# A change to a kernel

A Trainium2 kernel in raw Bass. Each change is traced through the code before it is run; then its result is given, and at the end why.

## The inputs

From the reference program:

~~~python
D_MODEL = 1024
BATCH = 1
SEQ = 512
DEPTH = 1
DEC_BATCH = 1
DEC_SEQ = 32
PAST_LEN = 1024
CHUNK = 64
Q_BLOCK = 128
ML_CHUNK = CHUNK
ML_HEADS = 4
ML_DK = 128
ML_DV = 128
SC_W = 512
CONV_W = 3
DA_HEADS = 4
DA_DQK = 64
DA_DV = 2 * DA_DQK
BR_W = 512
N_BRANCH = 3
D_FF = 2816
EPS = 1e-6
SPLIT_SIZES = (ML_HEADS * ML_DK, ML_HEADS * ML_DK, ML_HEADS * ML_DV, ML_HEADS * ML_DV, ML_HEADS, ML_HEADS,
               SC_W, SC_W, SC_W,
               DA_HEADS * 2 * DA_DQK, DA_HEADS * 2 * DA_DQK, DA_HEADS * DA_DV,
               N_BRANCH * D_MODEL)
IN_WIDTH = sum(SPLIT_SIZES)
kernel_name = "hybrid_mlstm_shortconv_diffattn_stream_step"
_drawn_inputs = setup_inputs
def setup_inputs(seed: int = 0) -> dict:
    key = jax.random.key(seed)
    ks = jax.random.split(key, 24)
    nrm = jax.random.normal
    f = jnp.float32
    return {
        "x_prompt": nrm(ks[0], (BATCH, SEQ, D_MODEL), f),
        "x_sample": nrm(ks[1], (DEC_BATCH, DEC_SEQ, D_MODEL), f),
        "cache_k": nrm(ks[2], (DEPTH, DEC_BATCH, PAST_LEN, DA_HEADS, 2 * DA_DQK), f),
        "cache_v": nrm(ks[3], (DEPTH, DEC_BATCH, PAST_LEN, DA_HEADS, DA_DV), f),
        "state_C": 0.1 * nrm(ks[4], (DEPTH, DEC_BATCH, ML_HEADS, ML_DK, ML_DV), f),
        "state_n": 0.1 * nrm(ks[5], (DEPTH, DEC_BATCH, ML_HEADS, ML_DK), f),
        "state_m": 0.5 * nrm(ks[6], (DEPTH, DEC_BATCH, ML_HEADS), f),
        "state_conv": nrm(ks[7], (DEPTH, DEC_BATCH, CONV_W - 1, SC_W), f),
        "state_ffn": nrm(ks[8], (DEPTH, DEC_BATCH, CONV_W - 1, 2 * D_FF), f),
        "norm1": 1.0 + 0.02 * nrm(ks[9], (DEPTH, D_MODEL), f),
        "w_in": nrm(ks[10], (DEPTH, D_MODEL, IN_WIDTH), f) * D_MODEL ** -0.5,
        "b_if": jnp.stack([0.1 * nrm(ks[11], (DEPTH, ML_HEADS), f),
                           3.0 + 0.1 * nrm(ks[12], (DEPTH, ML_HEADS), f)], axis=1),
        "ml_norm": 1.0 + 0.02 * nrm(ks[13], (DEPTH, ML_HEADS, ML_DV), f),
        "w_sc_conv": nrm(ks[14], (DEPTH, CONV_W, SC_W), f) * CONV_W ** -0.5,
        "da_lambda": 0.1 * nrm(ks[15], (DEPTH, 4, DA_DQK), f),
        "da_norm": 1.0 + 0.02 * nrm(ks[16], (DEPTH, DA_DV), f),
        "w_branch": nrm(ks[17], (DEPTH, N_BRANCH, BR_W, D_MODEL), f) * BR_W ** -0.5,
        "w_out": nrm(ks[18], (DEPTH, D_MODEL, D_MODEL), f) * D_MODEL ** -0.5,
        "norm2": 1.0 + 0.02 * nrm(ks[19], (DEPTH, D_MODEL), f),
        "w_up": nrm(ks[20], (DEPTH, D_MODEL, 2 * D_FF), f) * D_MODEL ** -0.5,
        "w_fconv": nrm(ks[21], (DEPTH, CONV_W, 2 * D_FF), f) * CONV_W ** -0.5,
        "w_down": nrm(ks[22], (DEPTH, D_FF, D_MODEL), f) * D_FF ** -0.5,
        "norm_f": 1.0 + 0.02 * nrm(ks[23], (D_MODEL,), f),
    }
def setup_inputs(seed=0):
    import zlib
    import numpy as np
    out = dict(_drawn_inputs(seed))
    spreads = {}
    factors = {'state_n': 3.988,
     'state_m': 3.271,
     'ml_norm': 8.0,
     'da_norm': 7.165,
     'norm2': 2.753,
     'norm_f': 2.909}
    for name, (base, spread) in spreads.items():
        noise = np.random.default_rng([zlib.crc32(name.encode()), seed]).standard_normal(out[name].shape)
        drawn = base * np.exp(spread * noise) if base else spread * noise
        out[name] = __import__('jax').numpy.asarray(drawn.astype(out[name].dtype))
    for name, factor in factors.items():
        out[name] = (out[name] * factor).astype(out[name].dtype)
    return out
~~~

## The kernel

This version passes the check below. Parts that the changes do not touch are left out, as marked.

~~~python
import concourse.bass as bass
from concourse import mybir
from contextlib import ExitStack
F32 = mybir.dt.float32
F32R = mybir.dt.float32r
ALU = mybir.AluOpType
ACT = mybir.ActivationFunctionType
AX = mybir.AxisListType
P = 128
DM = 1024
KD = DM // P
TP, TS, PAST = 512, 32, 1024
S0 = TP + 4
T = S0 + TS
HALF = T // 2
TILES = [(0, P), (P, P), (2 * P, P), (3 * P, P), (S0, TS)]
H = 4
BW = 512
DFF = 2816
JF = DFF // P
JU = 2 * JF
EPS = 1e-6
LAM_INIT = 0.2
NEG = -1e30
NRAW, NSPLIT = 2, 3
GROUP = KD * P
W_IN_AT = dict(mq=0, mk=512, mv=1024, mo=1536, sb=2056, sc=2568, sx=3080, dq=3592, dk=4104, dv=4616)
GATES_AT, BRANCH_AT = 2048, 5128
ML_ORDER = (4, 0, 1, 2, 3)
def streaming_encoder_step(nc, x_prompt, x_sample, cache_k, cache_v, state_C, state_n, state_m, state_conv,
# ... lines 31 to 35 left out
    def add(kind, *a):
        block_of[(kind, *a)] = len(block_of)
        ORDER.append((kind, a, block_of[(kind, *a)]))
    def unit(kind, *a):
        ORDER.append((kind, a, None))
# ... lines 41 to 78 left out
    fill = [("mo", 3)] + [(s, 0, j) for j in range(KD) for s in ("gt", "pr")]
# ... lines 80 to 111 left out
    BY_DVE = {"small", "xT", "tok", "gtr", "sx", "sb", "pr", "wo", "up", "dn", "state"}
    drained, count = {}, {"act": 0, "dve": 0}
    for kind, a, n in ORDER:
# ... lines 115 to 121 left out
        if kind in W_IN_AT or kind == "wo":
# ... lines 123 to 133 left out
    for kind, a, n in ORDER:
# ... lines 135 to 146 left out
    AHEAD = NSPLIT - 1
    tmp_slot, tmp_before, tmp_done, holder = {}, {}, {}, [None, None]
    def tmp_user(key, sem_name, value, slot=None):
        slot = (len(tmp_slot)) % 2 if slot is None else slot
        tmp_slot[key], tmp_before[key], tmp_done[key] = slot, holder[slot], (sem_name, value)
        holder[slot] = (sem_name, value)
    n_yl = 0
    for kind, a, n in ORDER:
        if kind in ("wo", "dn"):
# ... lines 156 to 159 left out
        elif kind in ("mo", "sb"):
# ... lines 161 to 171 left out
    with ctx:
        def sem(name):
            return ctx.enter_context(nc.semaphore(name))
        def up32(n):
            return (n + 31) // 32 * 32
        top = [up32(nc.sbuf_base)]
        def place(name, shape, at=None, dt=F32):
            size = 4
            for n in shape[1:]:
                size *= n
            here = top[0] if at is None else at
            if at is None:
                top[0] += up32(size)
                assert top[0] <= nc.sbuf_top, top[0] - nc.sbuf_top
            return nc.alloc_sbuf_tensor_at(name, shape, dt, offset=here)
        def span(floats):
            at = top[0]
            top[0] += up32(4 * floats)
            return at
        D = ctx.enter_context(nc.psum_tensor("D", [P, 4, 512], F32))
        X = ctx.enter_context(nc.psum_tensor("X", [P, 4, 512], F32))
        raw = place("raw", [P, NRAW, 2 * GROUP])
        w_h = place("w_h", [P, NSPLIT, GROUP], dt=F32R)
        w_l = place("w_l", [P, NSPLIT, GROUP], dt=F32R)
        xT = place("xT", [P, KD, T])
        H_AT = span(2 * KD * T)
        h_h = place("h_h", [P, KD, T], H_AT, F32R)
        h_l = place("h_l", [P, KD, T], H_AT + 4 * KD * T, F32R)
        tmp = place("tmp", [P, 2, T])
        ident = place("ident", [P, P])
        mean_w = place("mean_w", [P, P])
        causal = place("causal", [P, P])
        vec = place("vec", [P, 49])
        hist = place("hist", [P, 2, JU])
        fcw = place("fcw", [P, 3, JU])
        conv_last = place("conv_last", [P, 2, 2, 4])
        b_i, b_f, m_s = place("b_i", [H, 1]), place("b_f", [H, 1]), place("m_s", [H, 1])
        neg_lam = place("neg_lam", [P, 1])
        lam_e = place("lam_e", [P, 2])
        m_half = place("m_half", [P, 1])
        eps = place("eps", [P, 1])
# ... lines 213 to 222 left out
        M_AT, G_AT, K_AT = span(KD * T), span(KD * T), span(7360)
        Q_AT, DQ_AT, DK_AT, DV_AT, WORK_AT = span(4 * T), span(4 * T), span(4 * T), span(2560), span(2564)
        assert top[0] <= nc.sbuf_top, top[0] - nc.sbuf_top
        END_AT = top[0]
# ... lines 227 to 231 left out
        x_t = place("x_t", [P, 4, DM], K_AT)
        x_s = place("x_s", [TS, DM], G_AT)
        diag = place("diag", [P, 5, P], DK_AT + up32(4 * T))
        hn_x = place("hn_x", [P, 4, T], Q_AT)
        ssum = {1: place("ssum1", [P, T], DK_AT), 2: place("ssum2", [P, T], H_AT)}
        rstd = [place("rstd0", [P, T], DK_AT)[:], tmp[:, 1, :],
                place("rstd2", [P, T], H_AT + up32(4 * T))[:]]
        f_tmp = place("f_tmp", [P, 2, T], M_AT)
        k_out = place("k_out", [P, 5, 512], M_AT + 8 * T)
        sel = place("sel", [H, H, P], M_AT + 8 * T + 4 * 2560)
        rows_t = place("rows", [H, 8, T], G_AT)
        row = {nm: rows_t[:, i, :] for i, nm in enumerate(("lf", "ig", "cum", "m", "u", "g", "inter", "em"))}
        mkT = place("mkT", [P, 4, T], K_AT)
        mk_tok = place("mk_tok", [P, 5, H, P], K_AT + 16 * T)
        mv_tok = place("mv_tok", [P, 5, H, P + 1], K_AT + 16 * T + 4 * 2560)
        ml_junk = tmp[:, 0, :]
        mqT = place("mqT", [P, 4, T], Q_AT)
        dqT = place("dqT", [P, 4, T], DQ_AT)
        dkT = place("dkT", [P, 4, T], DK_AT)
# ... lines 251 to 266 left out
        A_AT = K_AT + up32(8 * (T + 2)) + 16 * T
# ... lines 268 to 280 left out
        FF_AT = M_AT + 8 * JF * T
        ups = place("ups", [P, 2, T + 2], FF_AT)
        acc = place("acc", [P, 2, 2, T], FF_AT + up32(8 * (T + 2)))
        ffn_last = place("ffn_last", [P, 2, 2, JU], FF_AT + up32(8 * (T + 2)) + 16 * T)
        assert FF_AT + up32(8 * (T + 2)) + 16 * T + 16 * JU <= END_AT
        Y_AT = H_AT + 2 * up32(4 * T)
        fst = place("fst", [P, 2, P], Y_AT)
        cst = place("cst", [16, P], Y_AT + 1024)
        yst = place("yst", [P, 4, DM], Y_AT + 1536)
        yst_s = place("yst_s", [TS, DM], Y_AT + 1536 + 16 * DM)
        assert Y_AT + 1536 + 20 * DM <= H_AT + 8 * KD * T
        sems = {}
        for nm in ("norm_mm sq_x rs_x diag_ready late_in acc_ready dense_done act_drained dve_drained small_in xs_in const_ready sq_done "
                   "sq_added rstd_ready rows_act rows_dve ml_scores ml_w ml_qi ml_pt ml_kw ml_num ml_c ml_rd ml_ssq "
                   "ml_rr ml_hn ml_ht ml_hm hl_dve hl_pool hn_dve hh_act wh_ready wl_ready part_used ck_in cv_in y_v y_h y_split yc_split "
                   "merged_v merged_h merged_split silu_done gh_ready gl_ready conv_done ck_tr ck_dve ck_act at_s at_mx at_exp at_wd at_tr at_wt at_o at_sq at_rr "
                   "at_on at_ot at_yc th_ready u_ready conv_kept merged_added hist_ready g_ready "
                   "lam_dve lam_act state_out y_out y_ready dve_chain act_chain pool_chain cst_ready yc_spare out_k out_v out_m out_C").split():
            sems[nm] = sem(nm)
        x_in = [sem(f"x_in{c}") for c in range(4)]
        raw_in = [sem(f"raw_in{i}") for i in range(NRAW)]
        S = sems
        def wait_drained(eng, n):
            e, v = drained[n]
            eng.wait_ge(S[e + "_drained"], v)
        def wait_tmp_free(eng, key):
            if tmp_before[key]:
                name, v = tmp_before[key]
                eng.wait_ge(S[name], v)
        def tmp_of(key):
            return tmp[:, tmp_slot[key], :]
        def dbuf(n):
            return D[:, 2 * (n % 2):2 * (n % 2) + 2, 0:HALF]
        def two(ap):
            return ap.rearrange("p (a b) -> p a b", a=2)
        def src_tok(name, j):
            return {"mk": mkT[:, j, :], "mv": f_tmp[:, j % 2, :], "dk": dkT[:, j, :], "dv": f_tmp[:, j % 2, :]}[name]
        def raw_view(g):
            item, k0, m, c0 = GROUPS[g]
            slot = raw[:, ITEMS.index(item) % NRAW, :]
            if item[0] == "if":
                return slot[:, 0:KD * 2 * H].rearrange("p (k f) -> p k f", k=KD)
            width = {"pr": 512, "dn": P}.get(item[0], 256)
            kc = {"pr": 4, "dn": 11}.get(item[0], KD)
            return slot[:, 0:kc * width].rearrange("p (k f) -> p k f", k=kc)[:, k0:k0 + m, c0:c0 + P]
        def split_view(w, g):
            m, f = GROUPS[g][2], 36 if GROUPS[g][0][0] == "if" else P
            return w[:, g % NSPLIT, 0:m * f].rearrange("p (k f) -> p k f", k=m)
        def wait_raw(eng, g):
            i = ITEMS.index(GROUPS[g][0])
            eng.wait_ge(raw_in[i % NRAW], 16 * (i // NRAW + 1))
        def wait_split_slot(eng, g):
            if g >= NSPLIT:
                name, v = group_used[g - NSPLIT]
                eng.wait_ge(S[name], v)
        def splits(n):
            return range(first_group[n] + AHEAD, first_group.get(n + 1, len(GROUPS)) + AHEAD)
        block = ctx.enter_context(nc.Block())
        @block.sync
        def _(sp):
            for c in range(4):
                sp.dma_start(x_t[:, c, :], x_prompt[0, P * c:P * c + P, :]).then_inc(x_in[c], 16)
            def small(dst, src):
                sp.dma_start(dst, src).then_inc(S["small_in"], 16)
            blocks = lambda ap: ap.rearrange("(j f) -> j f", f=P)
            for i, item in enumerate(ITEMS):
# ... lines 347 to 393 left out
            sp.wait_ge(S["state_out"], 64)
        @block.gpsimd
        def _(pool):
            g = nc.gpsimd
            chain = [0]
            def link(ins):
                chain[0] += 1
                ins.then_inc(S["pool_chain"], 1)
                pool.wait_ge(S["pool_chain"], chain[0])
            link(g.memset(ident[:], 0.0))
            g.affine_select(out=ident[:], in_=ident[:], compare_op=ALU.not_equal, fill=1.0, base=0,
                            pattern=[[-1, P]], channel_multiplier=1).then_inc(S["const_ready"], 1)
            g.memset(mean_w[:], 1.0 / DM).then_inc(S["const_ready"], 1)
            g.memset(xT[:, :, TP:S0], 0.0).then_inc(S["const_ready"], 1)
            link(g.memset(causal[:], 0.0))
            g.affine_select(out=causal[:], in_=causal[:], compare_op=ALU.is_ge, fill=NEG, base=0,
                            pattern=[[1, P]], channel_multiplier=-1).then_inc(S["const_ready"], 1)
            g.memset(eps[:], EPS).then_inc(S["const_ready"], 1)
            g.memset(m_half[:], -0.5).then_inc(S["const_ready"], 1)
            g.memset(C_p[:], 0.0).then_inc(S["const_ready"], 1)
            link(g.memset(sel[0:H], 0.0))
            g.affine_select(out=sel[0:H], in_=sel[0:H], compare_op=ALU.not_equal, fill=1.0, base=0,
                            pattern=[[-1, H], [0, P]], channel_multiplier=1).then_inc(S["const_ready"], 1)
            def rstd_small(x, scale, out, done):
                link(g.tensor_scalar(x, x, 1.0 / P, EPS, ALU.mult, ALU.add))
                link(g.tensor_tensor(x, x, m_half[0:x.shape[0], 0:1].to_broadcast(list(x.shape)), ALU.pow))
                g.tensor_tensor(out, x, scale, ALU.mult).then_inc(S[done], 1)
            def low_g(j):
                pool.wait_ge(S["gh_ready"], j + 1)
                g.tensor_tensor(g_l[:, j, :], acc[:, 0, j % 2, :], g_h[:, j, :].bitcast(F32), ALU.subtract)\
                    .then_inc(S["gl_ready"], 1)
            for kind, a, n in ORDER:
                if kind == "xT":
                    c, L = a[0], TILES[a[0]][1]
                    pool.wait_ge(S["sq_x"], c + 1)
                    s = ssx[0:L, c:c + 1]
                    link(g.tensor_scalar(s, s, 1.0 / DM, EPS, ALU.mult, ALU.add))
                    g.tensor_tensor(s, s, m_half[0:L, 0:1], ALU.pow).then_inc(S["rs_x"], 1)
                elif kind in ("wo", "dn"):
                    r = {"wo": 1, "dn": 2}[kind]
                    done = KD * (r - 1) + a[0]
                    pool.wait_ge(S["sq_done"], done + 1)
                    if a[0] == 0:
                        g.tensor_copy(ssum[r][:], tmp_of(("sq", r, 0))).then_inc(S["sq_added"], 1)
# ... lines 438 to 443 left out
                elif kind == "ml" and a[0] == 0:
                    u, c = a[1], ML_ORDER[a[1]]
                    L = TILES[c][1]
                    pool.wait_ge(S["ml_w"], u + 1)
                    if u >= 1:
                        pool.wait_ge(S["ml_num"], u)
                    wait_drained(pool, block_of[("tok", ("mk", 3))])
                    g.tensor_tensor(kw[0:L], mk_tok[0:L, c], w_ml[0:L, :, L - 1:L].to_broadcast([L, H, P]),
                                    ALU.mult).then_inc(S["ml_kw"], 1)
                elif kind == "ml" and a[0] == 1:
                    u, c = a[1], ML_ORDER[a[1]]
                    L = TILES[c][1]
                    pool.wait_ge(S["ml_ssq"], u + 1)
                    rstd_small(ssq[0:L, :], rden[0:L, :], rr[0:L, :], "ml_rr")
                    if c >= 3:
                        pool.wait_ge(S["ml_c"], u + 1)
                        Cn, oC, on_ = (C_p, p_C, p_n) if c == 3 else (C_s, s_C, s_n)
                        pool.dma_start(oC[0, 0].rearrange("h d e -> d h e"), Cn[:, :, 0:P]).then_inc(S["out_C"], 16)
                        pool.dma_start(on_[0, 0].rearrange("h d -> d h").unsqueeze(2), Cn[:, :, P:P + 1],
                                       allow_slow_non_contiguous=True)\
                            .then_inc(S["out_C"], 16)
                elif kind == "tok" and a[0] in (("dk", 3), ("dv", 3)):
                    wait_drained(pool, n)
                    tok, op, os, so = (k_out, p_k, s_k, "out_k") if a[0][0] == "dk" else \
                        (dv_tok[:].rearrange("p c h d -> p c (h d)"), p_v, s_v, "out_v")
                    pool.dma_start(op[0, 0].rearrange("(c p) h d -> p c (h d)", p=P), tok[:, 0:4, :])\
                        .then_inc(S[so], 16)
                    pool.dma_start(os[0, 0].rearrange("t h d -> t (h d)"), tok[0:TS, 4, :]).then_inc(S[so], 16)
                elif kind == "gtr":
                    pool.wait_ge(S["rows_dve"], 6)
                    pool.dma_start(p_m[0, 0].unsqueeze(1), row["m"][:, TP - 1:TP],
                                   allow_slow_non_contiguous=True).then_inc(S["out_m"], 16)
                    pool.dma_start(s_m[0, 0].unsqueeze(1), row["m"][:, T - 1:T],
                                   allow_slow_non_contiguous=True).then_inc(S["out_m"], 16)
                elif kind == "sx":
                    j = a[0]
                    pool.wait_ge(S["u_ready"], j + 1)
                    g.tensor_copy(conv_last[:, 0, :, j], u_c[:, j % 2, TP:TP + 2])
                    g.tensor_copy(conv_last[:, 1, :, j], u_c[:, j % 2, T:T + 2]).then_inc(S["conv_kept"], 1)
# ... lines 483 to 497 left out
                elif kind == "at" and a[0] == 3:
# ... lines 499 to 507 left out
                    link(g.tensor_copy(yh, src))
                    g.tensor_tensor(yl, src, yh.bitcast(F32), ALU.subtract).then_inc(S["yc_split"], 1)
                elif kind == "at" and a[0] == 0 and a[1] == 1:
                    for y in (yc_h, yc_l):
                        last = g.memset(y[:, :, TP:S0].bitcast(F32), 0.0)
                    last.then_inc(S["yc_spare"], 1)
                elif kind == "norm" and a[0] == 0:
                    for j in range(1, KD, 2):
                        pool.wait_ge(S["hh_act"], j + 1)
                        g.tensor_tensor(h_l[:, j, :], hn_x[:, j % 4, :], h_h[:, j, :].bitcast(F32), ALU.subtract)\
                            .then_inc(S["hl_pool"], 1)
                    g.memset(mv_tok[:, :, :, P:P + 1], 1.0).then_inc(S["const_ready"], 1)
                elif kind == "up":
                    j, part = a
# ... lines 522 to 543 left out
        def _(act):
            sc = nc.scalar
            chain = [0]
            def link(ins):
                chain[0] += 1
                ins.then_inc(S["act_chain"], 1)
                act.wait_ge(S["act_chain"], chain[0])
            act.dma_start(x_s[0:TS, :], x_sample[0]).then_inc(S["xs_in"], 16)
            for c, (_, L) in enumerate(TILES):
                act.wait_ge(x_in[c] if c < 4 else S["xs_in"], 16)
                if c >= 1:
                    act.wait_ge(S["sq_x"], c)
                sc.activation(tmp[0:L].rearrange("p a b -> p (a b)")[:, 0:DM], (x_t[:, c, :] if c < 4 else x_s[0:TS, :]),
                              ACT.Square, accum_out=ssx[0:L, c:c + 1]).then_inc(S["sq_x"], 1)
            def late(dst, src):
                act.dma_start(dst, src, allow_slow_non_contiguous=True).then_inc(S["late_in"], 16)
            late(b_i[:], b_if[0, 0].unsqueeze(1))
            late(b_f[:], b_if[0, 1].unsqueeze(1))
# ... lines 562 to 565 left out
            def split(g):
                wait_raw(act, g)
                wait_split_slot(act, g)
                src, dst = raw_view(g), split_view(w_h, g)
                if GROUPS[g][0][0] == "if":
                    sc.activation(dst[:, :, 0:H], src[:, :, 0:H], ACT.Copy)
                    sc.activation(dst[:, :, 32:36], src[:, :, H:2 * H], ACT.Copy).then_inc(S["wh_ready"], 1)
                else:
                    sc.activation(dst, src, ACT.Copy).then_inc(S["wh_ready"], 1)
            def high_g(j):
                act.wait_ge(S["g_ready"], j + 1)
                sc.activation(g_h[:, j, :], acc[:, 0, j % 2, :], ACT.Copy).then_inc(S["gh_ready"], 1)
            for g in range(AHEAD):
                split(g)
            def square_block(r, j, n):
                wait_drained(act, n)
                wait_tmp_free(act, ("sq", r, j))
                sc.activation(tmp_of(("sq", r, j)), xT[:, j, :], ACT.Square).then_inc(S["sq_done"], 1)
            for kind, a, n in ORDER:
# ... lines 585 to 756 left out
                elif kind == "up":
# ... lines 758 to 763 left out
                    sc.activation(acc[:, part, j % 2, :], ups[:, m % 2, 2:T + 2], ACT.Copy, scale=fcw[:, 2, jj:jj + 1])\
                        .then_inc(S["acc_ready"], 1)
                    if part == 1:
                        act.wait_ge(S["conv_done"], up_index[(j, 0)] + 1)
# ... lines 768 to 774 left out
                elif kind == "yT":
                    j = a[0]
                    act.wait_ge(S["dense_done"], n + 1)
                    b = 2 * (n % 2)
                    sc.activation(yst[:, :, P * j:P * j + P], D[:, b, :].rearrange("p (c f) -> p c f", c=4), ACT.Copy)
                    sc.activation(yst_s[0:TS, P * j:P * j + P], D[0:TS, b + 1, 0:P], ACT.Copy)\
                        .then_inc(S["act_drained"], 1)
        @block.vector
        def _(dve):
            v = nc.vector
            chain = [0]
            def link(ins):
                chain[0] += 1
                ins.then_inc(S["dve_chain"], 1)
                dve.wait_ge(S["dve_chain"], chain[0])
            def split(g):
# ... lines 791 to 793 left out
                if GROUPS[g][0][0] == "if":
# ... lines 795 to 798 left out
                    v.tensor_tensor(lo[:, :, 32:36], src[:, :, H:2 * H], hi[:, :, 32:36].bitcast(F32),
                                    ALU.subtract).then_inc(S["wl_ready"], 1)
                else:
                    dve.wait_ge(S["wh_ready"], g + 1)
                    v.tensor_tensor(lo, src, hi.bitcast(F32), ALU.subtract).then_inc(S["wl_ready"], 1)
            def combine(u, p0, p1):
                s = psum_p[:, u % 2, :]
                dve.wait_ge(S["at_exp"], u + 2)
                if u == 0:
                    dve.wait_ge(S["lam_dve"], 3)
                link(v.reciprocal(rsum[:, u % 4, :], s))
                link(v.scalar_tensor_tensor(out=kap[:], in0=s[:, 0:1], scalar=rsum[:, u % 4, 1:2], in1=neg_lam[:],
                                            op0=ALU.mult, op1=ALU.mult))
                v.scalar_tensor_tensor(out=p0, in0=p1, scalar=kap[:], in1=p0, op0=ALU.mult, op1=ALU.add)\
                    .then_inc(S["at_wd"], 1)
            for kind, a, n in ORDER:
# ... lines 815 to 819 left out
                if kind == "small":
                    v.memset(rstd[0][:, TP:S0], 0.0)
                    dve.wait_ge(S["dense_done"], n + 1)
                    link(v.tensor_copy(vec[:], D[:, b, 0:49]))
                    link(v.tensor_scalar(vec[:, 44:48], vec[:, 44:48], 0.5, None, ALU.mult))
                    link(v.tensor_scalar(vec[:, 48:49], vec[:, 48:49], 1.0 - LAM_INIT, None, ALU.mult))
                    v.tensor_copy(hist[:].rearrange("p a b -> p (a b)"), D[:, b, 49:49 + 2 * JU])
                    v.tensor_copy(fcw[:].rearrange("p a b -> p (a b)"), D[:, b + 1, 0:3 * JU])\
                        .then_inc(S["dve_drained"], 1)
                elif kind == "lam":
                    dve.wait_ge(S["late_in"], 6 * 16)
                    link(v.tensor_tensor(lam_p[:], lam_t[:, :, 0, :], lam_t[:, :, 1, :], ALU.mult))
                    v.reduce_sum(lam_e[:], lam_p[:], axis=AX.X).then_inc(S["lam_dve"], 2)
                    dve.wait_ge(S["lam_act"], 1)
                    link(v.tensor_scalar(neg_lam[:], lam_e[:, 1:2], -LAM_INIT, None, ALU.add))
                    v.tensor_tensor(neg_lam[:], neg_lam[:], lam_e[:, 0:1], ALU.subtract).then_inc(S["lam_dve"], 1)
                elif kind == "xT":
                    dve.wait_ge(S["dense_done"], n + 1)
                    c, (col, L) = a[0], TILES[a[0]]
                    v.tensor_copy(xT[:, :, col:col + L].rearrange("p (a j) t -> p a j t", a=2),
                                  D[:, b:b + 2, :].rearrange("p a (j t) -> p a j t", j=4)[:, :, :, 0:L])\
                        .then_inc(S["dve_drained"], 1)
                    dve.wait_ge(S["rs_x"], c + 1)
                    v.tensor_scalar(diag[0:L, c, 0:L], ident[0:L, 0:L], ssx[0:L, c:c + 1], None, ALU.mult)\
                        .then_inc(S["diag_ready"], 1)
                elif kind == "rstd":
                    for g in range(AHEAD):
# ... lines 847 to 849 left out
                    def low(j):
                        dve.wait_ge(S["hh_act"], j + 1)
                        v.tensor_tensor(h_l[:, j, :], hn_x[:, j % 4, :], h_h[:, j, :].bitcast(F32), ALU.subtract)\
                            .then_inc(S["hl_dve"], 1)
# ... lines 854 to 861 left out
                elif kind == "norm" and a[0] == 2:
                    wait_drained(dve, n)
                    for j in range(KD):
                        v.scalar_tensor_tensor(out=xT[:, j, :], in0=xT[:, j, :],
                                               scalar=vec[:, 2 * KD + j:2 * KD + j + 1],
                                               in1=rstd[2], op0=ALU.mult, op1=ALU.mult).then_inc(S["y_ready"], 1)
                elif kind == "if":
                    wait_drained(dve, n)
                    v.tensor_scalar(row["lf"], row["lf"], b_f[:], None, ALU.add).then_inc(S["rows_dve"], 1)
                    link(v.memset(row["em"], 1.0))
                    for col, _ in TILES:
                        last = v.memset(row["em"][:, col:col + 1], 0.0)
                    last.then_inc(S["rows_dve"], 1)
                elif kind == "rows" and a[0] == 1:
                    dve.wait_ge(S["rows_act"], 1)
                    dve.wait_ge(S["rows_dve"], 2)
                    v.scalar_tensor_tensor(out=row["lf"], in0=row["lf"], scalar=0.0, in1=row["g"], op0=ALU.min,
                                           op1=ALU.subtract).then_inc(S["rows_dve"], 1)
                    dve.wait_ge(S["rows_dve"], 3)
                    v.tensor_tensor_scan(row["cum"], row["em"], row["lf"], 0.0, ALU.mult, ALU.add)
                    v.memset(row["m"][:, TP:S0], 0.0)
                    v.tensor_tensor_scan(row["m"][:, 0:TP], row["lf"][:, 0:TP], row["ig"][:, 0:TP], 0.0,
                                         ALU.add, ALU.max).then_inc(S["rows_dve"], 2)
                    v.tensor_tensor_scan(row["m"][:, S0:T], row["lf"][:, S0:T], row["ig"][:, S0:T], m_s[:],
                                         ALU.add, ALU.max).then_inc(S["rows_dve"], 1)
                    dve.wait_ge(S["rows_dve"], 6)
                    v.tensor_tensor(row["g"], row["ig"], row["cum"], ALU.subtract)
                    v.tensor_tensor(row["u"], row["cum"], row["m"], ALU.subtract).then_inc(S["rows_dve"], 1)
                elif kind == "tok":
                    name, j = a[0]
                    dve.wait_ge(S["dense_done"], n + 1)
                    if name == "dv" or name == "mv":
                        dst = (mv_tok if name == "mv" else dv_tok)[:, :, j, 0:P]
                    elif name == "mk":
                        dst = mk_tok[:, :, j, :]
                    else:
                        dst = k_out[:, :, P * j:P * j + P]
                    v.tensor_copy(dst[:, 0:4, :], D[:, b, :].rearrange("p (c f) -> p c f", c=4))
                    v.tensor_copy(dst[0:TS, 4, :], D[0:TS, b + 1, 0:P]).then_inc(S["dve_drained"], 1)
                elif kind == "gtr":
                    dve.wait_ge(S["dense_done"], n + 1)
                    for t, s in ((gT, 0), (emT, 1)):
                        v.tensor_copy(t[:, 0:4, :], D[:, b + s, 0:16].rearrange("p (c h) -> p c h", c=4))
                        last = v.tensor_copy(t[0:TS, 4, :], D[0:TS, b + s, 16:20])
                    last.then_inc(S["dve_drained"], 1)
                elif kind == "ml":
                    stage, u = a
                    c = ML_ORDER[u]
                    col, L = TILES[c]
                    C = C_p if c < 4 else C_s
                    if stage == 0:
                        dve.wait_ge(S["ml_scores"], u + 1)
                        if u >= 1:
                            dve.wait_ge(S["ml_ht"], u)
                        inter = X[:, 2, :].rearrange("p (h t) -> p h t", h=H)
                        v.tensor_tensor(qi[:, :, 0:L], mqT[:, :, col:col + L], inter[:, :, 0:L], ALU.mult)
                        v.tensor_copy(il[:], inter[:, :, L - 1]).then_inc(S["ml_qi"], 1)
                        dve.wait_ge(S["ml_w"], u + 1)
                        scores = X[:, 1, :].rearrange("p (h t) -> p h t", h=H)
# ... lines 921 to 946 left out
                elif kind == "sample":
                    c = a[0]
                    dve.wait_ge(S["at_s"], c + 1)
                    v.tensor_reduce(nmax[:, 0, c:c + 1], X[:].rearrange("p a b -> p (a b)")[:, 0:1056], AX.X, ALU.max,
                                    negate=True).then_inc(S["at_mx"], 1)
                    if c == 1:
                        combine(0, prob[:, 0, :], prob[:, 1, :])
# ... lines 954 to 973 left out
                elif kind == "sx":
                    j = a[0]
                    dve.wait_ge(S["dense_done"], n + 1)
                    wait_drained(dve, block_of[("sc", j)])
                    u = u_c[:, j % 2, :]
# ... lines 979 to 981 left out
                    v.tensor_tensor(two(u[:, 2:T + 2]), dbuf(n), two(scb[:, j, :]), ALU.mult)\
                        .then_inc(S["dve_drained"], 1)
                    wait_drained(dve, n)
                    link(v.tensor_copy(u[:, S0:S0 + 2], vec[:, 36:44].rearrange("p (r j) -> p r j", r=2)[:, :, j]))
# ... lines 986 to 992 left out
                elif kind == "sb":
                    dve.wait_ge(S["dense_done"], n + 1)
                    wait_tmp_free(dve, ("sb", a[0]))
                    v.tensor_tensor(two(tmp_of(("sb", a[0]))), dbuf(n), two(scb[:, a[0], :]), ALU.mult)\
                        .then_inc(S["dve_drained"], 1)
                elif kind == "pr":
                    br, j = a
# ... lines 1000 to 1061 left out
        def _(pe):
            t = nc.tensor
            def product(n, x_h, x_l, wait_k=None):
                gs, kx = range(first_group[n], first_group[n + 1]), 0
                kall = sum(GROUPS[g][2] for g in gs)
                for g in gs:
# ... lines 1068 to 1070 left out
                    for k in range(GROUPS[g][2]):
# ... lines 1072 to 1078 left out
                        kx += 1
                    last.then_inc(S["dense_done" if g == gs[-1] else "part_used"], 1)
            def wait_h(r):
                def wait(k):
                    if r == 0:
                        pe.wait_ge(S[("hl_dve", "hl_pool")[k % 2]], k // 2 + 1)
                    else:
                        if k == KD - 2:
                            pe.wait_ge(S["sq_added"], KD)
                            mean_square(1, X, 0).then_inc(S["norm_mm"], 1)
                        pe.wait_ge(S["hl_dve"], KD // 2 + k + 1)
                return wait
            def mean_square(r, out, b):
                for half in range(2):
                    last = t.matmul(out[:, b + half, 0:HALF], mean_w[:], ssum[r][:, HALF * half:HALF * half + HALF],
                                    start=True, stop=True)
                return last
            for kind, a, n in ORDER:
# ... lines 1097 to 1099 left out
                if kind == "small":
                    pe.wait_ge(S["small_in"], 10 * 16)
                    t.transpose(D[:, b, 0:49], small_a[0:49, :], ident[0:49, 0:49])
                    t.transpose(D[:, b, 49:49 + 2 * JU], small_b[0:2 * JU, :], ident[0:2 * JU, 0:2 * JU])
                    t.transpose(D[:, b + 1, 0:66], small_c[0:66, 0, :], ident[0:66, 0:66])
                    t.transpose(D[:, b + 1, 66:132], small_c[0:66, 1, :], ident[0:66, 0:66])\
                        .then_inc(S["dense_done"], 1)
                elif kind == "xT":
                    c, L = a[0], TILES[a[0]][1]
                    if c == 0:
                        pe.wait_ge(S["const_ready"], 8)
                    pe.wait_ge(x_in[c] if c < 4 else S["xs_in"], 16)
                    src = x_t[:, c, :] if c < 4 else x_s[0:TS, :]
                    for j in range(KD):
                        last = t.transpose(D[:, b + j // 4, P * (j % 4):P * (j % 4) + L], src[:, P * j:P * j + P],
                                           ident[0:L, 0:L])
                    last.then_inc(S["dense_done"], 1)
                elif kind == "rstd":
                    for c, (_, L) in enumerate(TILES):
                        pe.wait_ge(S["diag_ready"], c + 1)
                        last = t.matmul(D[:, b + c // 4, P * (c % 4):P * (c % 4) + L], mean_w[0:L, :],
                                        diag[0:L, c, 0:L], start=True, stop=True)
                    last.then_inc(S["dense_done"], 1)
                elif kind == "norm":
                    if n is not None:
                        pe.wait_ge(S["sq_added"], 2 * KD)
                        mean_square(2, D, b).then_inc(S["dense_done"], 1)
                elif kind == "if":
                    product(n, h_h, h_l, wait_h(0))
# ... lines 1129 to 1145 left out
                elif kind == "tok":
# ... lines 1147 to 1149 left out
                    for c in range(4):
                        t.transpose(D[:, b, P * c:P * c + P], src[:, P * c:P * c + P], ident[:])
                    t.transpose(D[0:TS, b + 1, 0:P], src[:, S0:T], ident[:]).then_inc(S["dense_done"], 1)
                elif kind == "gtr":
                    pe.wait_ge(S["rows_act"], 2)
                    for s, nm in enumerate(("g", "em")):
                        for c, (col, L) in enumerate(TILES):
                            last = t.transpose(D[0:L, b + s, H * c:H * c + H], row[nm][:, col:col + L], ident[0:H, 0:H])
                    last.then_inc(S["dense_done"], 1)
                elif kind == "ml":
                    stage, u = a
                    c = ML_ORDER[u]
                    col, L = TILES[c]
                    C = C_p if c < 4 else C_s
                    hs = range(H)
                    if stage == 0:
                        if u == 0:
                            wait_drained(pe, block_of[("mq", 3)])
                        else:
                            pe.wait_ge(S["ml_c"], u)
                        lw = X[0:L, 0, :].rearrange("p (h t) -> p h t", h=H)[:, :, 0:L]
                        t.matmul(lw, ident[0:L, 0:L], causal[0:L, 0:L].unsqueeze(1).to_broadcast([L, H, L]),
                                 start=True, stop=False, skip_group_check=True)
                        for h in hs:
                            t.matmul(X[0:L, 0, P * h:P * h + L], sel[0:H, h, 0:L], row["u"][:, col:col + L],
                                     start=False, stop=h == H - 1, skip_group_check=True)
                        for h in hs:
                            t.matmul(X[0:L, 1, P * h:P * h + L], mkT[:, h, col:col + L], mqT[:, h, col:col + L],
                                     start=True, stop=True)
                        for h in hs:
                            last = t.matmul(X[:, 2, P * h:P * h + L], sel[0:H, h, :], row["inter"][:, col:col + L],
                                            start=True, stop=True)
                        last.then_inc(S["ml_scores"], 1)
                    elif stage == 1:
                        if u >= 1:
                            pe.wait_ge(S["ml_hm"], u)
                        pe.wait_ge(S["ml_pt"], u + 1)
                        pe.wait_ge(S["ml_qi"], u + 1)
                        pe.wait_ge(S["ml_kw"], u + 1)
                        if u == 0:
                            wait_drained(pe, block_of[("tok", ("mv", 3))])
                            pe.wait_ge(S["const_ready"], 9)
                        for h in hs:
                            o = X[0:L, h // 2, 129 * (h % 2):129 * (h % 2) + 129]
# ... lines 1194 to 1235 left out
                elif kind == "at":
                    stage, u = a
                    h, i = (u - 1) // 4, (u - 1) % 4
                    nk = P * (i + 1)
                    if stage == 0:
                        pe.wait_ge(S["at_exp"], u + 1)
                        if u == 1:
                            pe.wait_ge(S["at_wt"], 1)
                        for c in range(2):
                            d = slice(64 * c, 64 * c + 64)
                            t.matmul(X[:, c, 0:nk], dqT[d, h, P * i:P * i + P], dkT[d, h, 0:nk],
                                     start=True, stop=False, skip_group_check=True)
                            last = t.matmul(X[:, c, nk - 64:nk], causal[64:65, :], mean_w[64:65, 0:64], start=False,
                                            stop=True, skip_group_check=True)
                        last.then_inc(S["at_s"], 1)
                    elif stage == 1:
                        pe.wait_ge(S["at_wd"], u + 1)
                        if u == 0:
                            for kb in range(8):
                                t.transpose(X[:, kb // 4, P * (kb % 4):P * (kb % 4) + P], prob[:, 0, P * kb:P * kb + P],
                                            ident[:])
                            last = t.transpose(X[0:TS, 2, 0:P], prob[:, 0, PAST:PAST + TS], ident[:])
# ... lines 1258 to 1282 left out
                    else:
                        pe.wait_ge(S["at_on"], u + 1)
                        pe.wait_ge(S["at_wt"], min(u + 2, 17) if u else 1)
                        t.transpose(X[:, 2, 0:P], on[:, u % 2, :], ident[:]).then_inc(S["at_ot"], 1)
                elif kind == "state":
                    pe.wait_ge(S["hist_ready"], JU)
# ... lines 1289 to 1291 left out
                    t.transpose(D[0:16, b + 1, 0:P], conv_last[:].rearrange("p s r j -> p (s r j)"), ident[:])\
                        .then_inc(S["dense_done"], 1)
                elif kind == "yT":
                    j = a[0]
                    pe.wait_ge(S["y_ready"], j + 1)
                    for c in range(4):
                        t.transpose(D[:, b, P * c:P * c + P], xT[:, j, P * c:P * c + P], ident[:])
                    t.transpose(D[0:TS, b + 1, 0:P], xT[:, j, S0:T], ident[:]).then_inc(S["dense_done"], 1)
_INS = ["x_prompt", "x_sample", "cache_k", "cache_v", "state_C", "state_n", "state_m", "state_conv", "state_ffn",
        "norm1", "w_in", "b_if", "ml_norm", "w_sc_conv", "da_lambda", "da_norm", "w_branch", "w_out", "norm2",
        "w_up", "w_fconv", "w_down", "norm_f"]
_OUTS = [(1, TP, DM), (1, TS, DM),
# ... lines 1304 to 1307 left out
def kernel(**inputs):
# ... lines 1309 to 1313 left out
    for name in _INS:
        a = _np.ascontiguousarray(inputs[name])
        arrays[f"in_{name}"] = a
        args.append(nc.dram_tensor(f"in_{name}", a.shape, mybir.dt.from_np(a.dtype), kind="ExternalInput").ap())
    for i, shape in enumerate(_OUTS):
        args.append(nc.dram_tensor(f"out_{i}", shape, F32, kind="ExternalOutput").ap())
# ... lines 1320 to 1323 left out
~~~

## The check

Each version is built for the chip and then run in the instruction-level simulator with its race detector on. The run must end, and the outputs must be finite and agree with the reference within bounds. A version can fail by a data race, a semaphore race, a deadlock, NaN or inf, wrong values, a read of memory that it has not written, or a refusal by the build. The simulator fills memory that was never written with NaN and refuses most reads of bytes that still belong to an earlier tile. The race detector takes semaphore waits and drains, with what follows from them, as order. Queue order serves between TensorE's matmuls and transposes, except in the row-tile case below; on another engine it does not order a compute instruction's write after an earlier compute instruction's read, whatever the distance. It also counts as data races, when nothing orders them, two engines on one PSUM bank and 32-partition quadrant, reads included; two matmuls from different row tiles of one tiling mode into one bank and quadrant; and two Pool instructions in which different Q7 cores both read or both write the same 16 partitions, the cores being counted from each operand's start partition. A wait on an engine's compute instruction covers its earlier compute instructions. Most reads of SBUF or PSUM bytes last written under another tensor's name are refused, padding included.

## Change 1, to the kernel above

~~~diff
--- before.py
+++ after.py
@@ -197,10 +197,13 @@
         H_AT = span(2 * KD * T)
         h_h = place("h_h", [P, KD, T], H_AT, F32R)
         h_l = place("h_l", [P, KD, T], H_AT + 4 * KD * T, F32R)
+        TMP_AT = top[0]
         tmp = place("tmp", [P, 2, T])
-        ident = place("ident", [P, P])
-        mean_w = place("mean_w", [P, P])
-        causal = place("causal", [P, P])
+        ident_r = place("ident", [P, P], dt=F32R)
+        mean_r = place("mean_w", [P, P], dt=F32R)
+        causal = place("causal", [P, P], dt=F32R)
+        ident, mean_w = ident_r[:].bitcast(F32), mean_r[:].bitcast(F32)
+        sel = place("sel", [36, H])
         vec = place("vec", [P, 49])
         hist = place("hist", [P, 2, JU])
         fcw = place("fcw", [P, 3, JU])
@@ -238,7 +241,9 @@
                 place("rstd2", [P, T], H_AT + up32(4 * T))[:]]
         f_tmp = place("f_tmp", [P, 2, T], M_AT)
         k_out = place("k_out", [P, 5, 512], M_AT + 8 * T)
-        sel = place("sel", [H, H, P], M_AT + 8 * T + 4 * 2560)
+        ui = place("ui", [36, 2, T], G_AT, F32R)
+        bd_u = place("bd_u", [36, H, P], M_AT + 8 * T + 4 * 2560, F32R)
+        bd_i = place("bd_i", [36, H, P], TMP_AT + up32(4 * T), F32R)
         rows_t = place("rows", [H, 8, T], G_AT)
         row = {nm: rows_t[:, i, :] for i, nm in enumerate(("lf", "ig", "cum", "m", "u", "g", "inter", "em"))}
         mkT = place("mkT", [P, 4, T], K_AT)
@@ -290,7 +295,7 @@
         yst_s = place("yst_s", [TS, DM], Y_AT + 1536 + 16 * DM)
         assert Y_AT + 1536 + 20 * DM <= H_AT + 8 * KD * T
         sems = {}
-        for nm in ("norm_mm sq_x rs_x diag_ready late_in acc_ready dense_done act_drained dve_drained small_in xs_in const_ready sq_done "
+        for nm in ("ui_ready bd_ready norm_mm sq_x rs_x diag_ready late_in acc_ready dense_done act_drained dve_drained small_in xs_in const_ready sq_done "
                    "sq_added rstd_ready rows_act rows_dve ml_scores ml_w ml_qi ml_pt ml_kw ml_num ml_c ml_rd ml_ssq "
                    "ml_rr ml_hn ml_ht ml_hm hl_dve hl_pool hn_dve hh_act wh_ready wl_ready part_used ck_in cv_in y_v y_h y_split yc_split "
                    "merged_v merged_h merged_split silu_done gh_ready gl_ready conv_done ck_tr ck_dve ck_act at_s at_mx at_exp at_wd at_tr at_wt at_o at_sq at_rr "
@@ -400,20 +405,29 @@
                 chain[0] += 1
                 ins.then_inc(S["pool_chain"], 1)
                 pool.wait_ge(S["pool_chain"], chain[0])
-            link(g.memset(ident[:], 0.0))
-            g.affine_select(out=ident[:], in_=ident[:], compare_op=ALU.not_equal, fill=1.0, base=0,
+            link(g.memset(ident, 0.0))
+            g.affine_select(out=ident_r[:], in_=ident_r[:], compare_op=ALU.not_equal, fill=1.0, base=0,
                             pattern=[[-1, P]], channel_multiplier=1).then_inc(S["const_ready"], 1)
-            g.memset(mean_w[:], 1.0 / DM).then_inc(S["const_ready"], 1)
+            g.memset(mean_w, 1.0 / DM).then_inc(S["const_ready"], 1)
             g.memset(xT[:, :, TP:S0], 0.0).then_inc(S["const_ready"], 1)
-            link(g.memset(causal[:], 0.0))
+            link(g.memset(causal[:].bitcast(F32), 0.0))
             g.affine_select(out=causal[:], in_=causal[:], compare_op=ALU.is_ge, fill=NEG, base=0,
                             pattern=[[1, P]], channel_multiplier=-1).then_inc(S["const_ready"], 1)
             g.memset(eps[:], EPS).then_inc(S["const_ready"], 1)
             g.memset(m_half[:], -0.5).then_inc(S["const_ready"], 1)
             g.memset(C_p[:], 0.0).then_inc(S["const_ready"], 1)
-            link(g.memset(sel[0:H], 0.0))
-            g.affine_select(out=sel[0:H], in_=sel[0:H], compare_op=ALU.not_equal, fill=1.0, base=0,
-                            pattern=[[-1, H], [0, P]], channel_multiplier=1).then_inc(S["const_ready"], 1)
+            link(g.memset(sel[:], 0.0))
+            g.affine_select(out=sel[0:H], in_=sel[0:H], compare_op=ALU.not_equal, fill=float(DM), base=0,
+                            pattern=[[-1, H]], channel_multiplier=1).then_inc(S["const_ready"], 1)
+            def block_diagonal(u):
+                col, L = TILES[ML_ORDER[u]]
+                if u >= 1:
+                    pool.wait_ge(S["ml_scores"], u)
+                for i, out in enumerate((bd_u, bd_i)):
+                    last = g.tensor_tensor(out[:, :, 0:L],
+                                           ui[:, i, col:col + L].bitcast(F32).unsqueeze(1).to_broadcast([36, H, L]),
+                                           sel[:].unsqueeze(2).to_broadcast([36, H, L]), ALU.mult)
+                last.then_inc(S["bd_ready"], 1)
             def rstd_small(x, scale, out, done):
                 link(g.tensor_scalar(x, x, 1.0 / P, EPS, ALU.mult, ALU.add))
                 link(g.tensor_tensor(x, x, m_half[0:x.shape[0], 0:1].to_broadcast(list(x.shape)), ALU.pow))
@@ -453,6 +467,8 @@
                 elif kind == "ml" and a[0] == 1:
                     u, c = a[1], ML_ORDER[a[1]]
                     L = TILES[c][1]
+                    if u < 4:
+                        block_diagonal(u + 1)
                     pool.wait_ge(S["ml_ssq"], u + 1)
                     rstd_small(ssq[0:L, :], rden[0:L, :], rr[0:L, :], "ml_rr")
                     if c >= 3:
@@ -470,6 +486,8 @@
                         .then_inc(S[so], 16)
                     pool.dma_start(os[0, 0].rearrange("t h d -> t (h d)"), tok[0:TS, 4, :]).then_inc(S[so], 16)
                 elif kind == "gtr":
+                    pool.wait_ge(S["ui_ready"], 1)
+                    block_diagonal(0)
                     pool.wait_ge(S["rows_dve"], 6)
                     pool.dma_start(p_m[0, 0].unsqueeze(1), row["m"][:, TP - 1:TP],
                                    allow_slow_non_contiguous=True).then_inc(S["out_m"], 16)
@@ -868,6 +886,7 @@
                 elif kind == "if":
                     wait_drained(dve, n)
                     v.tensor_scalar(row["lf"], row["lf"], b_f[:], None, ALU.add).then_inc(S["rows_dve"], 1)
+                    v.memset(row["inter"][:, TP:S0], 0.0)
                     link(v.memset(row["em"], 1.0))
                     for col, _ in TILES:
                         last = v.memset(row["em"][:, col:col + 1], 0.0)
@@ -887,6 +906,16 @@
                     dve.wait_ge(S["rows_dve"], 6)
                     v.tensor_tensor(row["g"], row["ig"], row["cum"], ALU.subtract)
                     v.tensor_tensor(row["u"], row["cum"], row["m"], ALU.subtract).then_inc(S["rows_dve"], 1)
+                    dve.wait_ge(S["rows_dve"], 7)
+                    v.memset(ui[:].bitcast(F32), 0.0)
+                elif kind == "rows" and a[0] == 2:
+                    dve.wait_ge(S["rows_act"], 2)
+                    v.tensor_copy(sel[32:36], sel[0:H])
+                    v.tensor_copy(ui[0:H, 0, :], row["u"])
+                    link(v.tensor_copy(ui[0:H, 1, :], row["inter"]))
+                    for i, nm in enumerate(("u", "inter")):
+                        last = v.tensor_tensor(ui[32:36, i, :], row[nm], ui[0:H, i, :].bitcast(F32), ALU.subtract)
+                    last.then_inc(S["ui_ready"], 1)
                 elif kind == "tok":
                     name, j = a[0]
                     dve.wait_ge(S["dense_done"], n + 1)
@@ -1167,19 +1196,17 @@
                             wait_drained(pe, block_of[("mq", 3)])
                         else:
                             pe.wait_ge(S["ml_c"], u)
-                        lw = X[0:L, 0, :].rearrange("p (h t) -> p h t", h=H)[:, :, 0:L]
-                        t.matmul(lw, ident[0:L, 0:L], causal[0:L, 0:L].unsqueeze(1).to_broadcast([L, H, L]),
+                        pe.wait_ge(S["bd_ready"], u + 1)
+                        lw, inter = (X[:, i, :].rearrange("p (h t) -> p h t", h=H)[:, :, 0:L] for i in (0, 2))
+                        t.matmul(lw[0:L], ident_r[0:L, 0:L], causal[0:L, 0:L].unsqueeze(1).to_broadcast([L, H, L]),
                                  start=True, stop=False, skip_group_check=True)
-                        for h in hs:
-                            t.matmul(X[0:L, 0, P * h:P * h + L], sel[0:H, h, 0:L], row["u"][:, col:col + L],
-                                     start=False, stop=h == H - 1, skip_group_check=True)
+                        t.matmul(lw[0:L], mean_r[0:36, 0:L], bd_u[:, :, 0:L], start=False, stop=True,
+                                 skip_group_check=True)
                         for h in hs:
                             t.matmul(X[0:L, 1, P * h:P * h + L], mkT[:, h, col:col + L], mqT[:, h, col:col + L],
                                      start=True, stop=True)
-                        for h in hs:
-                            last = t.matmul(X[:, 2, P * h:P * h + L], sel[0:H, h, :], row["inter"][:, col:col + L],
-                                            start=True, stop=True)
-                        last.then_inc(S["ml_scores"], 1)
+                        t.matmul(inter, mean_r[0:36, :], bd_i[:, :, 0:L], start=True, stop=True)\
+                            .then_inc(S["ml_scores"], 1)
                     elif stage == 1:
                         if u >= 1:
                             pe.wait_ge(S["ml_hm"], u)
@@ -1245,7 +1272,7 @@
                             d = slice(64 * c, 64 * c + 64)
                             t.matmul(X[:, c, 0:nk], dqT[d, h, P * i:P * i + P], dkT[d, h, 0:nk],
                                      start=True, stop=False, skip_group_check=True)
-                            last = t.matmul(X[:, c, nk - 64:nk], causal[64:65, :], mean_w[64:65, 0:64], start=False,
+                            last = t.matmul(X[:, c, nk - 64:nk], causal[64:65, :], mean_r[64:65, 0:64], start=False,
                                             stop=True, skip_group_check=True)
                         last.then_inc(S["at_s"], 1)
                     elif stage == 1:
~~~

### Trace

**Step 1. The hunks.**
- Placement: `TMP_AT`; `ident_r`, `mean_r` and `causal` become F32R; `ident` and `mean_w` become F32 bitcasts; `sel` [36, H] gets its own place.
- `ui` [36, 2, T] over `rows_t` at `G_AT`; `bd_u` where the old `sel` stood; `bd_i` over `tmp` slot 1.
- Semaphores `ui_ready`, `bd_ready`.
- Pool: constants through the new views, `sel` filled with 1024, `block_diagonal(u)`.
- Pool `ml` stage 1 and `gtr`: calls of it.
- DVE `if`: memset of the `inter` gap. DVE `rows` 1: wait 7, memset of `ui`. DVE `rows` 2: new branch.
- PE `ml` stage 0: X banks 0 and 2, wait on `bd_ready`. PE `at`: mask operand F32R.

**Step 2. Places and bytes.** T = 548, so a row is 2192 B. `tmp` is 4384 B. `bd_i` starts at up32(2192) = 2208 and takes 4·128·4 = 2048 B, ending at 4256 < 4384. Slot 1 starts at 2192, so slot 0 (`ml_junk`) is untouched. `bd_u` runs from 4384 + 10240 = 14624 to 16672 of the 17536 B M span, starting where `k_out` ends. `ui` takes 2·2192 = 4384 B, exactly rows `lf` and `ig`. The standing growth is 32 B for `sel`.
The printed allocations add up to: raw 16384, splits 24576, xT 17536, H 35072, tmp 4384, three constants 1536, small ones 1408, M and G 35072, K 29440, three Q-sized 26304, DV 10240, WORK 10272: 212224 B, plus 32. The base, the top and the places in lines 213 to 222 are left out, so no margin follows.

**Step 3. Constants.** Is the `const_ready` count kept? ident 1, mean 2, xT gap 3, causal 4, eps 5, m_half 6, C_p 7, sel 8. PE waits for 8 at the first `xT`, and `mv_tok` gives 9. The count holds. The memset of all 36 rows of `sel` is linked before the select on rows 0 to 3. Old uses such as `ident[0:49, 0:49]` and `mean_w[0:L, :]` slice an F32 view and keep their dtype. `mean_r` holds 1/1024, a power of two, so the F32R reading is exact. The memsets through a bitcast have the same form as the `yc_h` memset.

**Step 4. DVE memsets.** Could the `ui` memset destroy live rows? `rows_dve` goes: `if` 2, `lf` 3, two scans 5, sample scan 6, `u` 7. The wait for 7 covers the scans and `g = ig - cum`, the last printed readers of `lf` and `ig` on DVE. ACT's first use of `lf` is before `rows_act` 1. ACT's second rows unit is left out; it would need `cum`, `m` or `u`, but this is not printed.
The `inter` gap 512 to 515 is cleared, so a whole-row copy of `inter` reads no unwritten bytes there. The linked `em` memset covers that clear. `u` has all columns, since `cum` is scanned over T and `m` has its gap cleared.

**Step 5. DVE `rows` 2.** `sel[32:36]` copies rows 0 to 3; Pool's write reaches DVE through `const_ready` 8, PE, and `dense_done` of `xT`. Output quadrant 1, input quadrant 0: a single input, legal. The subtraction has both inputs starting at partition 0, so no mixed-quadrant pair arises. Its read of `ui[0:H]` follows `link`, whose wait also covers the first copy and the `ui` memset.

Is `v.tensor_copy(ui[0:H, 0, :], row["u"])` ordered after `v.memset(ui[:].bitcast(F32), 0.0)`? The memset increments nothing, and `rows_act` 2 need not cover it. Elsewhere the code links such a pair (`link(v.memset(row["em"], 1.0))`). A DVE increment between the two units, answered through PE's `dense_done`, would cover it; the order of units is left out. The check denies queue order by name only to a write after a read. The Trainium skill says a following Vector operation ordinarily waits for the pipeline to empty, and warns that this does not make a same-engine read-after-write safe. This stays a possible race, not a shown one.

**Step 6. `block_diagonal`, by trips.** u = 0 at `gtr`: waits `ui_ready` 1, tile 4, col 516, L 32; writes `bd_u[:, :, 0:32]` and `bd_i`, `bd_ready` 1. u = 1, called in stage 1 of unit 0: waits `ml_scores` 1, so PE has read both buffers; tile 0, L 128, `bd_ready` 2. u = 3: waits `ml_scores` 3, `bd_ready` 4. u = 4, called from unit 3: `ml_scores` 4, tile 3, `bd_ready` 5; at unit 4, `u < 4` fails. PE waits 1 to 5. Both operands start at partition 0, so each Q7 core keeps its own partitions, and Pool touches only SBUF.

Deadlock? PE stage 0 of u + 1 needs `ml_c` u + 1, hence stage 1 of u on PE. Pool issues `kw` of u before its stage 1 call, and that call waits only for scores already given. For `gtr`, `ui_ready` needs `rows_act` 2, for which PE's `gtr` waits as well. No cycle shows, provided that a `rows` 2 unit stands in the order, which the left-out lines fix.

**Step 7. `tmp` slot 1.** Who else holds it? The first squares cover 1024 of 1096 floats; Pool waited on `sq_x` 5 in `xT`. The `sq` users come at `wo` and `dn`, and `rstd[1]` at `norm` 1. `mo` and `sb` users are assigned in left-out lines 161 to 171. `fill` starts with 17 entries, `mo` 3 and 16 others. A `mo` or `sb` write between `gtr` and unit 4's scores would clash; none is printed there. A writer after the ML units follows `ml_scores` 5, on which their readers depend.

**Step 8. PE arithmetic.** Row k of `bd` is 1024 times the high part for k = 0..3 on head k, the low part for 32..35, and zero on rows 4..31, where `ui` and `sel` are both zeroed. Times 1/1024 and summed over 36 rows, each output partition gets `u[h, t]`: the old result to high-plus-low precision. For L = 32 the bank 0 output is 32 partitions, [32, 4, 32]; for L = 128 it is 512 columns, one bank. The group starts on `causal` and accumulates once over the same columns. Bank 2 is one started matmul on 128 partitions. Increment and DVE readers are unchanged.

**Step 9. `at` mask.** Both operands are F32R: `causal[64:65, :]` and `mean_r[64:65, 0:64]`, giving 0 or about -1e27, still decisive. Rows, bank and flags are as before. `ident_r` is exact with ones and zeros, so F32R leaves the ML causal mask sound too.

**Step 10. Forecast.** No certain fault follows. The open points are the unlinked `ui` memset before its overwrite and the left-out holders of `tmp` slot 1, both data races if they fail. The riskiest new access is `bd_i` in `tmp` reused per unit; `pool.wait_ge(S["ml_scores"], u)` closes the reuse. A pass is the likelier result, with a race as the chief alternative.

Verdict before the run: it passes the check (chance of passing: 71 in 100).

### Result

The version failed with a data race.

~~~text
RaceCondition: Single-core race (core 0)
WRITE(ui_100) without proper synchronization with prior op WRITE(ui_100) which is DVE instruction #68, but this WRITE is only synchronized with DVE instructions through #67.
Prior Instruction I-2553 : DVE Memset wait:S[rows_dve]>=7 out=[dt.float32@ui_100_set:[[1096, 36], [1, 1096]]] mode=Const constant=0 
Current Instruction I-2564 : DVE TensorCopy out=[dt.float32r@ui_100_set:[[1096, 4], [1, 548]]] in=[dt.float32@rows_103_set+2192:[[4384, 4], [1, 548]]] 
~~~

## Trying a fix

Step 5 left this pair open: DVE instruction #68, I-2553, is the `ui` memset, and I-2564 is the copy of `row["u"]`, synchronized only through #67. The memset must signal its own completion and be waited for; `link` at the memset covers every later write.

~~~diff
--- before.py
+++ after.py
@@ -908,5 +908,5 @@
                     v.tensor_tensor(row["u"], row["cum"], row["m"], ALU.subtract).then_inc(S["rows_dve"], 1)
                     dve.wait_ge(S["rows_dve"], 7)
-                    v.memset(ui[:].bitcast(F32), 0.0)
+                    link(v.memset(ui[:].bitcast(F32), 0.0))
                 elif kind == "rows" and a[0] == 2:
                     dve.wait_ge(S["rows_act"], 2)
~~~

The link raises `dve_chain` from the memset and makes DVE wait for it, so both copies and the two subtractions into `ui` follow it. No space changes, and the chain counts itself, so no other printed count moves. The wait is for an instruction that is already issued, so it adds no cycle. What remains is a second fault hidden behind this one, chiefly a left-out holder of `tmp` slot 1 beside `bd_i`. That keeps the forecast below certainty. Chance of passing: 77 in 100.

The patched version passed the check.

The pass confirms that the missing order was the fault and that one `link` supplies it; the patched version was not run on a chip. The patch cures: the memset's completion is awaited. "The memset must signal its own completion" is too strict: an awaited increment on a later DVE compute instruction covers it too. No other printed place needs mending.

## Why change 1 failed

The message gives the deciding rule: two unsynchronized DVE writes to one place race, queue order notwithstanding. Before the change there was no `ui`. Where DVE overwrote its own bytes in row `em` and row `lf`, a `link` or a wait on `rows_dve` stood before the second write.

On a chip, only the checker objects, as far as the Trainium skill's Vector engine model goes. There an instruction whose output starts in another quadrant than the last output into the same memory is held until all earlier Vector instructions have finished. In the failing code the `sel[32:36]` copy stands between the two writes, starting in quadrant 1 after the memset in quadrant 0, so it is held, and the next `ui` copy, back in quadrant 0, is held too. Not run on a chip.

The trace in hindsight. Step 5 met the exact pair and asked the right question, then left it as "a possible race, not a shown one". It left room for queue order to serve a write after a write, because only a write after a read is denied by name. The check takes "semaphore waits and drains" as order and grants queue order only to TensorE. Step 5 itself quoted the evidence: `link(v.memset(row["em"], 1.0))` precedes the column writes, a pure overwrite on DVE that the passing code links.

It also considered a DVE increment between the two units, answered through PE. The order of units is left out, so the printed lines do not settle whether one stands there; the run shows that none covered the memset. Step 10 therefore ranked the fault too low in "No certain fault follows".

Step 7's other suspicion, holders of `tmp` slot 1, is unchanged in the patched version and raised no objection there. The byte total in step 2 and the `bd_ready` trips in step 6 recount correctly.

To carry over. When a change adds a Vector write whose bytes a later Vector instruction overwrites, wholly or in part, look for a drain between the two, or for a semaphore increment on the first write, or on a Vector compute instruction after it, that is waited for before the overwrite, directly or through another engine; under this race detector DVE queue order is not enough.
